# A change to a kernel

A Trainium2 kernel in Tile for eight cores. Each change is traced through the code before it is run; then its result is given, and at the end why.

## The inputs

From the reference program:

~~~python
D_MODEL = 1024
BATCH = 1
SEQ = 1024
DEPTH = 1
MEM_LEN = 256
C_CONV = D_MODEL
CONV_WIDTH = 31
SB_HEADS = 16
SB_HEAD_DIM = D_MODEL // SB_HEADS
D_ATT = SB_HEADS * SB_HEAD_DIM
N_BRANCHES = 2
D_IN = 2 * C_CONV + 3 * D_ATT + N_BRANCHES * D_MODEL
Q_BLOCK = 128
XA_HEADS = 4
XA_HEAD_DIM = D_MODEL // XA_HEADS
PEER_HEADS = 8
PEER_KEYS = 128
PEER_EXPERTS = PEER_KEYS * PEER_KEYS
PEER_QDIM = 256
PEER_HALF = PEER_QDIM // 2
PEER_TOPK = 16
TOK_BLOCK = 128
EPS = 1e-6
kernel_name = "hybrid_conv_stickbreak_peer_block"
_drawn_inputs = setup_float32
def setup_float32(seed: int = 0) -> dict:
    key = jax.random.key(0)
    ks = jax.random.split(key, 26)
    def nrm(k, shape, scale):
        return jax.random.normal(k, shape, jnp.float32) * scale
    def gain(k, shape):
        return 1.0 + 0.01 * jax.random.normal(k, shape, jnp.float32)
    L = DEPTH
    return {
        "x": nrm(ks[0], (BATCH, SEQ, D_MODEL), 1.0),
        "mem": nrm(ks[1], (BATCH, MEM_LEN, D_MODEL), 1.0),
        "norm_mix_g": gain(ks[2], (L, D_MODEL)),
        "w_in": nrm(ks[3], (L, D_MODEL, D_IN), D_MODEL ** -0.5),
        "b_gate": nrm(ks[4], (L, N_BRANCHES * D_MODEL), 0.1),
        "conv_dw_w": nrm(ks[5], (L, CONV_WIDTH, C_CONV), CONV_WIDTH ** -0.5),
        "conv_dw_b": nrm(ks[6], (L, C_CONV), 0.02),
        "conv_ln_g": gain(ks[7], (L, C_CONV)),
        "conv_ln_b": nrm(ks[8], (L, C_CONV), 0.02),
        "w_conv_out": nrm(ks[9], (L, C_CONV, D_MODEL), C_CONV ** -0.5),
        "w_attn_out": nrm(ks[10], (L, D_ATT, D_MODEL), D_ATT ** -0.5),
        "w_out": nrm(ks[11], (L, D_MODEL, D_MODEL), D_MODEL ** -0.5),
        "norm_xattn_g": gain(ks[12], (L, D_MODEL)),
        "norm_mem_g": gain(ks[13], (L, D_MODEL)),
        "w_xq": nrm(ks[14], (L, D_MODEL, D_MODEL), D_MODEL ** -0.5),
        "w_xkv": nrm(ks[15], (L, D_MODEL, 2 * D_MODEL), D_MODEL ** -0.5),
        "w_xo": nrm(ks[16], (L, D_MODEL, D_MODEL), D_MODEL ** -0.5),
        "norm_ffn_g": gain(ks[17], (L, D_MODEL)),
        "w_peer_q": nrm(ks[18], (L, D_MODEL, PEER_HEADS * PEER_QDIM), D_MODEL ** -0.5),
        "peer_sub_keys": nrm(ks[19], (L, 2, PEER_KEYS, PEER_HALF), PEER_HALF ** -0.5),
        "peer_u": nrm(ks[20], (L, PEER_EXPERTS, D_MODEL), D_MODEL ** -0.5),
        "peer_v": nrm(ks[21], (L, PEER_EXPERTS, D_MODEL), PEER_HEADS ** -0.5),
        "norm_final_g": gain(ks[22], (D_MODEL,)),
    }
def setup_float32(seed=0):
    import zlib
    import numpy as np
    out = dict(_drawn_inputs(seed))
    spreads = {}
    factors = {'norm_mix_g': 4.025,
     'conv_ln_g': 5.307,
     'conv_ln_b': 3.843,
     'norm_xattn_g': 8.0,
     'norm_mem_g': 8.0,
     'norm_ffn_g': 26.352,
     'norm_final_g': 31.792}
    for name, (base, spread) in spreads.items():
        noise = np.random.default_rng([zlib.crc32(name.encode()), seed]).standard_normal(out[name].shape)
        drawn = base * np.exp(spread * noise) if base else spread * noise
        out[name] = __import__('jax').numpy.asarray(drawn.astype(out[name].dtype))
    for name, factor in factors.items():
        out[name] = (out[name] * factor).astype(out[name].dtype)
    return out
def setup_inputs():
    return {k: jnp.asarray(v).astype(jnp.bfloat16) for k, v in setup_float32(0).items()}
~~~

## The kernel

This version passes the check below. Parts that the changes do not touch are left out, as marked.

~~~python
import random
import concourse.bass as bass
from concourse import mybir
from concourse.masks import make_identity
DT = mybir.dt
F32, BF, HF = DT.float32, DT.bfloat16, DT.float16
AL = mybir.AluOpType
AF = mybir.ActivationFunctionType
AX = mybir.AxisListType
RG = [list(range(8))]
CORES = ("core_a", "core_b", "hbm")
EPS = 1e-6
# ... lines 13 to 20 left out
NPE, NPO = 8, 6
LIFE = {
    "xn": (16384, 0, 0), "xh": (16384, 0, 2), "xl": (16384, 0, 2),
    "wq": (2048, 0, 1), "wk": (2048, 0, 1), "wv": (2048, 0, 1),
    "wa": (2048, 0, 1), "wg": (2048, 0, 1), "wc": (2048, 0, 2), "wt": (2048, 0, 2),
    "rbc": (4096, 0, 2), "diag": (NPE * 256, 0, 3),
    "memn": (4096, 0, 2), "wxk": (2048, 0, 2), "wxv": (2048, 0, 2),
    "mh": (4096, 2, 2), "ml": (4096, 2, 2), "kv32": (2048, 2, 2), "rmb": (1024, 2, 2),
    "kvs": (2048, 2, 4), "kvall": (16384, 4, 9),
    "t0": (4096, 1, 2), "t1": (4096, 1, 2), "t2": (4096, 1, 2),
    "qh": (2048, 1, 4), "ql": (2048, 1, 4), "kh": (2048, 1, 4), "kl": (2048, 1, 4),
    "vh": (2048, 1, 4), "vl": (2048, 1, 4),
    "b0": (4096, 2, 4), "b1": (4096, 2, 4), "c0": (4128, 2, 4), "c1": (4128, 2, 4),
    "w0": (2048, 2, 4), "w1": (2048, 2, 4), "w2": (2048, 2, 4), "w3": (2048, 2, 4),
# ... lines 35 to 58 stand in the diff
}
def _pack(order, limit):
    pos = {}
    for n in order:
        sz, s, e = LIFE[n]
        sz = (sz + 31) // 32 * 32
        busy = sorted((pos[m], pos[m] + (LIFE[m][0] + 31) // 32 * 32) for m in pos
# ... lines 66 to 85 left out
def kernel(tc, ins, outs):
    nc = tc.nc
    V, S, G, PE, SY = nc.vector, nc.scalar, nc.gpsimd, nc.tensor, nc.sync
    pid = nc.partition_id()
# ... lines 90 to 93 left out
    with tc.sbuf_pool(name="cst", bufs=1) as cp, tc.sbuf_pool(name="main", bufs=1) as mp, \
            tc.psum_pool(name="pb", bufs=3) as pb, tc.psum_pool(name="psm", bufs=2) as psm:
        def T(n, shape, dt):
            return mp.tile(shape, dt, name=n + "_t", tag=n, offset=pos[n])
        def big(dt=F32, w=1024):
            return pb.tile([128, w], dt, name="big", tag="big")
        def sm(dt=F32, w=512):
            return psm.tile([128, w], dt, name="sm", tag="sm")
# ... lines 102 to 107 left out
        def coll(*x):
            colls(x)
        A2A = "R p S f -> S p R f"
        AG = "R p f -> S p R f"
        def bc(ap, n):
            return ap.unsqueeze(1).to_broadcast([128, n, ap.shape[-1]])
        def bl_(ap, n):
            return ap.unsqueeze(2).to_broadcast([128, ap.shape[1], n])
        xn = T("xn", [128, 8, 1024], BF)
        vn0 = cp.tile([8, 128], BF, name="vn0")
        S.dma_start(out=vn0[:], in_=ins["norm_mix_g"][0].rearrange("(a b) -> a b", b=128))
# ... lines 119 to 132 left out
        wq = wslice("wq", 2048)
        wk = wslice("wk", 3072)
# ... lines 135 to 146 left out
        DWW, DWB, BG0, BG1, GMEM, GXA, GFFN, LNG, LNB, GFIN = 0, 31, 32, 33, 34, 42, 50, 58, 66, 74
        xo = T("xo", [128, 1024], BF)
        SY.dma_start(out=xo[:], in_=ins["x"][0, bass.ds(pid * 128, 128), :])
        memn = T("memn", [128, 2, 1024], BF)
        SY.dma_start(out=memn[:], in_=ins["mem"][0].rearrange("(a p) d -> p a d", p=128))
        wkv_ = ins["w_xkv"][0].rearrange("(k p) n -> p k n", p=128)
        wxk = T("wxk", [128, 8, 128], BF)
        SY.dma_start(out=wxk[:], in_=wkv_[:, :, bass.ds(pid * 128, 128)])
        wxv = T("wxv", [128, 8, 128], BF)
        SY.dma_start(out=wxv[:], in_=wkv_[:, :, bass.ds(pid * 128 + 1024, 128)])
        wc = wslice("wc", 5120)
        wt = wslice("wt", 6144)
        skn = cp.tile([128, 2, 128], BF, name="skn")
        SY.dma_start(out=skn[:], in_=ins["peer_sub_keys"][0].rearrange("a n c -> n a c"))
        def wfull(n, src):
            w = T(n, [128, 8, 1024], BF)
            SY.dma_start(out=w[:], in_=src.rearrange("(k p) n -> p k n", p=128))
            return w
        idf = cp.tile([128, 128], F32, name="idf")
        make_identity(nc, idf[:])
        idb = cp.tile([128, 128], BF, name="idb")
        V.tensor_copy(idb[:], idf[:])
        idh = cp.tile([128, 128], HF, name="idh")
        V.tensor_copy(idh[:], idf[:])
        onb = cp.tile([128, 128], BF, name="onb")
        V.memset(onb[:], 1.0 / 1024)
        zero = cp.tile([128, 1], F32, name="zero")
        V.memset(zero[:], 0.0)
        epsT = cp.tile([128, 1], F32, name="epsT")
        V.memset(epsT[:], EPS)
        msk = cp.tile([128, 128], BF, name="msk")
        V.memset(msk[:], 0.0)
        G.affine_select(out=msk[:], in_=msk[:], pattern=[[-1, 128]], compare_op=AL.is_gt, fill=-1e30, base=0, channel_multiplier=1)
        ioi = cp.tile([128, 128], DT.int32, name="ioi")
# ... lines 181 to 188 stand in the diff
        V.tensor_copy(gmx[:], pv[:, 0:8])
        xh = T("xh", [128, 8, 1024], HF)
        xl = T("xl", [128, 8, 1024], HF)
        for k in range(8):
            ps = sm(BF, 1024) if k % 2 else big(BF, 2048)
            for t in range(8):
                PE.transpose(ps[:, t * 128:(t + 1) * 128], xn[:, t, k * 128:(k + 1) * 128], idb[:])
            S.activation(xh[:, k, :], ps[:, 0:1024], AF.Copy, scale=gmx[:, k:k + 1])
            V.scalar_tensor_tensor(xl[:, k, :], ps[:, 0:1024], gmx[:, k:k + 1], xh[:, k, :], AL.mult, AL.subtract)
        ssq = cp.tile([128, 8], F32, name="ssq")
        junk = cp.tile([128, 1024], BF, name="junk")
        for t in range(8):
            S.activation(junk[:], xn[:, t, :], AF.Square, accum_out=ssq[:, t:t + 1])
        rst = cp.tile([128, 8], F32, name="rst")
        S.activation(rst[:], ssq[:], AF.Sqrt, scale=1.0 / 1024, bias=epsT[:])
        V.reciprocal(rst[:], rst[:])
        def gemm1(w, lo=True):
            ps = big()
            for hf in range(2):
                sl = slice(hf * 512, hf * 512 + 512)
                for k in range(8):
                    PE.matmul(ps[:, sl], w[:, k, :], xh[:, k, sl], start=(k == 0), stop=(k == 7 and not lo))
                    if lo:
                        PE.matmul(ps[:, sl], w[:, k, :], xl[:, k, sl], start=False, stop=(k == 7))
# ... lines 213 to 220 left out
        pv = sm(BF, 1024)
        PE.transpose(pv[:, 0:90], vn[:, :], idb[0:90, 0:90])
        vT = cp.tile([128, 90], F32, name="vT")
        V.tensor_copy(vT[:], pv[:, 0:90])
        rbc = T("rbc", [128, 1024], F32)
        for hf in range(2):
            pr = sm()
            for t in range(4):
                tt = hf * 4 + t
                PE.matmul(pr[:, t * 128:(t + 1) * 128], rst[:, tt:tt + 1].to_broadcast([128, 128]), idf[:], start=True, stop=True)
            S.activation(rbc[:, hf * 512:hf * 512 + 512], pr[:], AF.Copy)
# ... lines 232 to 245 stand in the diff
        S.activation(tg[:], tg[:], AF.Sigmoid)
        V.tensor_tensor(tg[:], tg[:], rbc[:], AL.mult)
        u = T("u", [128, 1056], HF)
        V.memset(u[:, 0:30], 0.0)
        u32 = T("u32", [128, 1056], F32)
# ... lines 251 to 258 stand in the diff
            for k in range(8):
                PE.matmul(pvv[:, sl], xh[:, k, sl], wv[:, k, :], start=(k == 0), stop=False)
                PE.matmul(pvv[:, sl], xl[:, k, sl], wv[:, k, :], start=False, stop=(k == 7))
        v32 = tmp()
        V.tensor_tensor(v32[:].rearrange("p (a b) -> p a b", b=128), pvv[:].rearrange("p (a b) -> p a b", b=128),
                        bl_(rst[:], 128), AL.mult)
        vh = T("vh", [128, 8, 128], HF)
        S.activation(vh[:].rearrange("p a b -> p (a b)"), v32[:], AF.Copy)
        vl = T("vl", [128, 8, 128], HF)
        G.tensor_tensor(vl[:].rearrange("p a b -> p (a b)"), v32[:], vh[:].rearrange("p a b -> p (a b)"), AL.subtract)
        Wc = wfull("Wc", ins["w_conv_out"][0])
        ps = sm(BF, 1024)
        for k in range(8):
            PE.transpose(ps[:, k * 128:(k + 1) * 128], xo[:, k * 128:(k + 1) * 128], idb[:])
        xT = T("xT", [128, 1024], BF)
        S.activation(xT[:], ps[:], AF.Copy)
        skT = cp.tile([128, 2, 128], BF, name="skT")
        ps = sm(BF, 1024)
        for a in range(2):
            PE.transpose(ps[:, a * 128:(a + 1) * 128], skn[:, a, :], idb[:])
        V.tensor_copy(skT[:].rearrange("p a b -> p (a b)"), ps[:, 0:256])
        kvs = T("kvs", [128, 1024], BF)
        def mem_a():
            mh = T("mh", [128, 8, 256], BF)
            ml = T("ml", [128, 8, 256], BF)
            for kk in range(2):
                ps = sm(BF, 1024)
                for k4 in range(4):
                    for a in range(2):
                        k = kk * 4 + k4
                        PE.transpose(ps[:, k4 * 256 + a * 128:k4 * 256 + a * 128 + 128], memn[:, a, k * 128:(k + 1) * 128], idb[:])
                for k4 in range(4):
# ... lines 291 to 301 left out
        def mem_b(mh, ml, rsm):
            prm = sm()
            for a in range(2):
                PE.matmul(prm[:, a * 128:(a + 1) * 128], rsm[:, a:a + 1].to_broadcast([128, 128]), idf[:], start=True, stop=True)
# ... lines 306 to 308 left out
            pk = sm()
            for k in range(8):
                PE.matmul(pk[:, 0:256], wxk[:, k, :], mh[:, k, :], start=(k == 0), stop=False)
                PE.matmul(pk[:, 0:256], wxk[:, k, :], ml[:, k, :], start=False, stop=(k == 7))
            V.tensor_tensor(kv32[:, 0, :], pk[:, 0:256], rmb[:], AL.mult)
            pk2 = sm()
            for a in range(2):
                for k in range(8):
                    PE.matmul(pk2[:, a * 128:(a + 1) * 128], mh[:, k, a * 128:(a + 1) * 128], wxv[:, k, :], start=(k == 0), stop=False)
                    PE.matmul(pk2[:, a * 128:(a + 1) * 128], ml[:, k, a * 128:(a + 1) * 128], wxv[:, k, :], start=False, stop=(k == 7))
            V.tensor_tensor(kv32[:, 1, :].rearrange("p (a b) -> p a b", b=128), pk2[:, 0:256].rearrange("p (a b) -> p a b", b=128),
                            bl_(rsm[:], 128), AL.mult)
            kvv = kvs[:].rearrange("p (a h n) -> p a h n", a=2, h=2)
            V.tensor_copy(kvv[:, :, 0, :], kv32[:])
            V.tensor_tensor(kvv[:, :, 1, :], kv32[:], kvv[:, :, 0, :], AL.subtract)
        snd1 = T("snd1", [128, 8, 3, 128], F32)
        def gate(gi, w, col):
            ps = gemm1(w, False)
            tg = tmp()
            V.tensor_tensor(tg[:], ps[:], rbc[:], AL.mult)
            S.activation(snd1[:, :, 1 + gi, :], tg[:].rearrange("p (a b) -> p a b", b=128), AF.Sigmoid, bias=vT[:, col:col + 1])
        ya = T("ya", [128, 1024], F32)
        yb = T("yb", [128, 1024], F32)
        yc = T("yc", [128, 1024], F32)
        def conv_v(j0, j1):
            for j in range(NPE + NPO + j0, min(31, NPE + NPO + j1)):
                wj = vT[:, DWW + j:DWW + j + 1]
                if j == NPE + NPO:
# ... lines 337 to 349 stand in the diff
                for j in range(NPE):
                    PE.matmul(ps[:, hf * 512:hf * 512 + 512], diag[:, j, :], u[:, j + hf * 512:j + hf * 512 + 512],
                              start=(j == 0), stop=(j == NPE - 1))
            return ps
        cts = []
        for n in range(2):
            c = T("c%d" % n, [128, 1032], F32)
            V.memset(c[:, 1024:1025], 1.0)
            cts.append(c)
        snd2 = T("snd2", [128, 8, 128], F32)
        HS = (slice(0, 64), slice(64, 128))
        def qk(i):
            n = 128 * (i + 1)
            qs = slice(i * 128, i * 128 + 128)
            zs = [big(), big()]
            for c0 in range(0, n, 512):
                c1 = min(n, c0 + 512)
                cs = slice(c0, c1)
                for m, (qq, kk) in enumerate(((qh, kh), (qh, kl), (ql, kh))):
                    for h in range(2):
                        PE.matmul(zs[h][:, cs], qq[HS[h], qs], kk[HS[h], cs], start=(m == 0), stop=(m == 2 and c1 < n))
            for h in range(2):
                PE.matmul(zs[h][:, n - 128:n], idb[:], msk[:], start=False, stop=True)
            return zs
        def chain(i, zs):
            n = 128 * (i + 1)
            ws = []
            for h in range(2):
                b = T("b%d" % h, [128, 1024], F32)
                S.activation(b[:, 0:n], zs[h][:, 0:n], AF.Sigmoid, scale=-0.125)
                c = cts[h]
# ... lines 381 to 387 stand in the diff
            n = 128 * (i + 1)
            wTs = []
            for h in range(2):
                pt = sm(HF, 1024)
                for j in range(i + 1):
                    PE.transpose(pt[:, j * 128:(j + 1) * 128], ws[h][:, j * 128:(j + 1) * 128], idh[:])
                wT = T("T%d" % h, [128, 1024], HF)
                S.activation(wT[:, 0:n], pt[:, 0:n], AF.Copy)
                wTs.append(wT)
            po = sm()
            for j in range(i + 1):
                for m, vv in enumerate((vh, vl)):
                    for h in range(2):
                        PE.matmul(po[HS[h], 0:128], vv[:, j, HS[h]], wTs[h][:, j * 128:(j + 1) * 128],
                                  start=(j == 0 and m == 0), stop=(j == i and m == 1))
            V.tensor_copy(snd2[:, i, :], po[:, 0:128])
        def un_load(e):
# ... lines 405 to 446 stand in the diff
        coll(rcv2[:], snd2[:], "rearrange", A2A)
        uT = T("uT", [128, 8, 2048], BF)
        def u_prep(e):
            un = uns[e]
            ps = sm(BF, 1024)
            for k in range(8):
                PE.transpose(ps[:, k * 128:(k + 1) * 128], un[:, k * 128:(k + 1) * 128], idb[:])
            o = uT[:, :, e * 128:(e + 1) * 128]
            i_ = ps[:].rearrange("p (a b) -> p a b", b=128)
            if e % 2:
                V.tensor_copy(o, i_)
            else:
# ... lines 459 to 483 stand in the diff
        yh = T("ah", [128, 8, 128], HF)
        V.tensor_copy(yh[:], y)
        ps = sm()
        colsum(yh[:], ps, slice(0, 128))
        colsum(ysq[:], ps, slice(128, 256))
        st = cp.tile([128, 3, 128], F32, name="st")
        V.tensor_copy(st[:, 0, :], ps[:, 0:128])
        V.tensor_tensor(st[:, 1, :], st[:, 0, :], st[:, 0, :], AL.mult)
# ... lines 492 to 590 stand in the diff
        ge = [T("ge%d" % h, [128, 16, 512], BF) for h in range(2)]
        def a_unit(n):
            h, e = n // 8, n % 8 * 2
            ps = big()
            for e2 in range(2):
                for k in range(8):
                    PE.matmul(ps[:, e2 * 512:e2 * 512 + 512], uT[:, k, (e + e2) * 128:(e + e2 + 1) * 128],
                              h3all[:, :, k, h * 64:h * 64 + 64], start=(k == 0), stop=(k == 7))
            S.activation(ge[h][:, e:e + 2, :].rearrange("p e t -> p (e t)"), ps[:], AF.Gelu_apprx_tanh)
        NA = 11
        for n in range(NA):
            a_unit(n)
        TV = cp.tile([128, 16, 16], F32, name="TV")
        TI = cp.tile([128, 16, 16], DT.uint32, name="TI")
        for g in range(16):
            V.max(TV[:, g, 0:8], sc[:, g, :])
            V.max_index(TI[:, g, 0:8], TV[:, g, 0:8], sc[:, g, :])
# ... lines 608 to 615 stand in the diff
        V.tensor_tensor(cand[:], TVv[:, :, 0, :].unsqueeze(3).to_broadcast([128, 8, 16, 16]),
                        TVv[:, :, 1, :].unsqueeze(2).to_broadcast([128, 8, 16, 16]), AL.add)
        BV = cp.tile([128, 8, 16], F32, name="BV")
        BI = cp.tile([128, 8, 16], DT.uint32, name="BI")
        for h in range(8):
            ch = cand[:, h].rearrange("p a b -> p (a b)")
            V.max(BV[:, h, 0:8], ch)
            V.max_index(BI[:, h, 0:8], BV[:, h, 0:8], ch)
            V.match_replace(ch, BV[:, h, 0:8], ch, -3e38)
            V.max(BV[:, h, 8:16], ch)
            V.max_index(BI[:, h, 8:16], BV[:, h, 8:16], ch)
        AR = cp.tile([128, 8, 16], DT.uint32, name="AR")
# ... lines 628 to 686 stand in the diff
                o = ge[h][:, e:e + 4, :].rearrange("p e (r t) -> p e r t", r=8)
                V.tensor_tensor(o, o, Gr[h][:, :, e:e + 4, :].rearrange("p r e t -> p e r t"), AL.mult)
        def v_part(h, q):
            snd = T("s%d%d" % (h, q), [128, 8, 4, 64], BF)
            for d2 in range(2):
                ps = big()
                for dd in range(2):
                    d = q * 4 + d2 * 2 + dd
                    for e in range(16):
                        PE.matmul(ps[:, dd * 512:dd * 512 + 512], Vw[:, e, d * 128:(d + 1) * 128], ge[h][:, e, :],
                                  start=(e == 0), stop=(e == 15))
                S.activation(snd[:, :, d2 * 2:d2 * 2 + 2, :].rearrange("p r d t -> p d r t"),
                             ps[:].rearrange("p (d r t) -> p d r t", d=2, r=8), AF.Copy)
            rc = T("r%d%d" % (h, q), [128, 8, 4, 64], BF)
            coll(rc[:].rearrange("p r d t -> p r (d t)"), snd[:].rearrange("p r d t -> p r (d t)"), "rearrange", A2A)
            return rc
        def finish(h, rcs):
            ps = sm()
            for q in range(2):
                for r in range(8):
                    PE.matmul(ps[:, q * 256:q * 256 + 256], idb[:], rcs[q][:, r, :, :].rearrange("p d t -> p (d t)"),
                              start=(r == 0), stop=(r == 7))
            x3 = T("x3%d" % h, [128, 8, 64], F32)
            V.tensor_tensor(x3[:], ps[:].rearrange("p (d t) -> p d t", t=64), x2[:, :, h * 64:h * 64 + 64], AL.add)
            sq = T("sq%d" % h, [128, 8, 64], BF)
            S.activation(sq[:], x3[:], AF.Square)
            xg_ = T("xg%d" % h, [128, 8, 64], F32)
            V.tensor_tensor(xg_[:], x3[:], bl_(vT[:, GFIN:GFIN + 8], 64), AL.mult)
            pf = sm()
            for d in range(8):
                PE.matmul(pf[0:64, 0:1], sq[:, d, :], onb[:, 0:1], start=(d == 0), stop=(d == 7))
# ... lines 718 to 720 left out
            pt = big()
# ... lines 722 to 737 left out
~~~

## The check

Each version is built for the chip and then run in the instruction-level simulator with its race detector on. The run must end, and the outputs must be finite and agree with the reference within bounds. A version can fail by a data race, a semaphore race, a deadlock, NaN or inf, wrong values, a read of memory that it has not written, or a refusal by the build. The simulator fills memory that was never written with NaN and refuses most reads of bytes that still belong to an earlier tile. Tile gives a tile its slot at its first write; tiles of one tag take their slots in the order in which the code first writes them, while other ready work may be reordered; a deadlock over slots is found when the kernel is built.

## Change 1, to the kernel above

~~~diff
--- before.py
+++ after.py
@@ -35,24 +35,25 @@
     "T0": (2048, 2, 4), "T1": (2048, 2, 4),
     "snd2": (4096, 2, 5), "u": (2112, 1, 3), "u32": (4224, 1, 3), "ya": (4096, 1, 3), "yb": (4096, 1, 3), "yc": (4096, 1, 3),
     "snd1": (12288, 2, 4), "rcv1": (12288, 4, 8), "rcv2": (4096, 5, 8),
-    "Wc": (16384, 1, 7), "Wa": (16384, 3, 8), "Wo": (16384, 3, 8),
-    "Wxq": (16384, 4, 9), "Wxo": (16384, 7, 10), "Wpq0": (16384, 8, 11), "Wpq1": (16384, 9, 11),
+    "Wc": (16384, 1, 7), "Wa": (16384, 2, 8), "Wo": (16384, 3, 8),
+    "Wxq": (16384, 4, 9), "Wxo": (16384, 7, 10),
     "xo": (2048, 0, 1), "xT": (2048, 1, 8),
-    "un0": (2048, 4, 6), "un1": (2048, 4, 6), "un2": (2048, 4, 6), "un3": (2048, 4, 6),
+    "un0": (2048, 4, 8), "un1": (2048, 4, 8), "un2": (2048, 4, 8), "un3": (2048, 4, 8),
     "uT": (32768, 5, 13),
     "k0": (4096, 5, 11), "k1": (4096, 5, 11), "k2": (4096, 5, 11), "k3": (4096, 5, 11),
-    "ah": (2048, 5, 10), "al": (2048, 5, 10), "bh": (2048, 7, 10), "bl": (2048, 7, 10),
+    "ah": (2048, 5, 11), "al": (2048, 5, 11), "bh": (2048, 7, 11), "bl": (2048, 7, 11),
     "x1": (4096, 8, 10), "p": (2048, 9, 10), "pT": (2048, 9, 10),
     "x2": (4096, 10, 16), "h3": (2048, 10, 11), "h3all": (16384, 10, 13),
-    "pq": (4096, 11, 12), "sc": (8192, 11, 12),
+    "wpo": (4096, 2, 3), "wpT": (4096, 3, 4), "Wps": (4096, 4, 9), "Wpa": (32768, 9, 11),
+    "sc": (8192, 11, 12),
     "Vw": (32768, 11, 15),
     "ge0": (16384, 12, 15), "ge1": (16384, 12, 15),
     "Gs0": (16384, 13, 14), "Gs1": (16384, 13, 14), "Gr0": (16384, 13, 15), "Gr1": (16384, 14, 15),
     "s00": (4096, 15, 16), "s01": (4096, 15, 16), "s10": (4096, 15, 16), "s11": (4096, 15, 16),
     "r00": (4096, 15, 16), "r01": (4096, 15, 16), "r10": (4096, 15, 16), "r11": (4096, 15, 16),
-    "cand": (8192, 12, 12), "eq1": (8192, 12, 12), "eq2": (8192, 12, 12),
-    "sel": (1536, 12, 13), "selT": (1536, 13, 13),
-    "oA0": (2048, 13, 13), "oA1": (2048, 13, 13), "oB0": (2048, 13, 13), "oB1": (2048, 13, 13),
+    "cand": (8192, 12, 12), "eq1": (4096, 12, 12), "eq2": (4096, 12, 12),
+    "sel": (768, 12, 13), "selT": (1536, 13, 13),
+    "oA0": (4096, 13, 13), "oA1": (4096, 13, 13), "oB0": (4096, 13, 13), "oB1": (4096, 13, 13),
     "x30": (2048, 15, 16), "x31": (2048, 15, 16), "xg0": (2048, 15, 16), "xg1": (2048, 15, 16),
     "sq0": (1024, 15, 16), "sq1": (1024, 15, 16),
     "os0": (2048, 15, 16), "os1": (2048, 15, 16), "oa0": (16384, 15, 16), "oa1": (16384, 15, 16),
@@ -181,8 +182,6 @@
         G.iota(ioi[:], [[1, 128]], base=0, channel_multiplier=0)
         ioh = cp.tile([128, 128], HF, name="ioh")
         V.tensor_copy(ioh[:], ioi[:])
-        io16 = cp.tile([128, 16], F32, name="io16")
-        V.tensor_copy(io16[:], ioi[:, 0:16])
         pv = sm(BF, 1024)
         PE.transpose(pv[:, 0:8], vn0[:, :], idb[0:8, 0:8])
         gmx = cp.tile([128, 8], F32, name="gmx")
@@ -232,14 +231,14 @@
         diag = T("diag", [128, NPE, 128], HF)
         for j in range(NPE):
             G.tensor_scalar(diag[:, j, :], idh[:], vT[:, DWW + j:DWW + j + 1], None, AL.mult)
-        def hilo(w, nh, nl):
+        def hilo(w, nh, nl, eng):
             ps = gemm1(w)
             q32 = tmp()
             V.tensor_tensor(q32[:], ps[:], rbc[:], AL.mult)
             h = T(nh, [128, 1024], BF)
             S.activation(h[:], q32[:], AF.Copy)
             l = T(nl, [128, 1024], BF)
-            G.tensor_tensor(l[:], q32[:], h[:], AL.subtract)
+            eng.tensor_tensor(l[:], q32[:], h[:], AL.subtract)
             return h, l
         tg = tmp()
         V.tensor_tensor(tg[:], psg[:], rbc[:], AL.mult)
@@ -251,8 +250,8 @@
         V.memset(u32[:, 0:30], 0.0)
         V.tensor_tensor(u32[:, 30:1054], psa[:], tg[:], AL.mult)
         S.activation(u[:, 30:1054], u32[:, 30:1054], AF.Copy)
-        qh, ql = hilo(wq, "qh", "ql")
-        kh, kl = hilo(wk, "kh", "kl")
+        qh, ql = hilo(wq, "qh", "ql", G)
+        kh, kl = hilo(wk, "kh", "kl", V)
         pvv = big()
         for t in range(8):
             sl = slice(t * 128, t * 128 + 128)
@@ -337,13 +336,33 @@
                     V.tensor_scalar(ya[:], u32[:, j:j + 1024], wj, vT[:, DWB:DWB + 1], AL.mult, AL.add)
                 else:
                     V.scalar_tensor_tensor(ya[:], u32[:, j:j + 1024], wj, ya[:], AL.mult, AL.add)
-        for j in range(NPE, NPE + NPO):
-            wj = vT[:, DWW + j:DWW + j + 1]
-            if j == NPE:
-                G.tensor_scalar(yb[:], u32[:, j:j + 1024], wj, None, AL.mult)
-            else:
-                G.tensor_scalar(yc[:], u32[:, j:j + 1024], wj, None, AL.mult)
-                G.tensor_tensor(yb[:], yb[:], yc[:], AL.add)
+        def conv_g(j0, j1):
+            for j in range(NPE + j0, min(NPE + NPO, NPE + j1)):
+                wj = vT[:, DWW + j:DWW + j + 1]
+                if j == NPE:
+                    G.tensor_scalar(yb[:], u32[:, j:j + 1024], wj, None, AL.mult)
+                else:
+                    G.tensor_scalar(yc[:], u32[:, j:j + 1024], wj, None, AL.mult)
+                    G.tensor_tensor(yb[:], yb[:], yc[:], AL.add)
+        wpo = T("wpo", [128, 8, 256], BF)
+        SY.dma_start(out=wpo[:], in_=ins["w_peer_q"][0].rearrange("(k p) n -> p k n", p=128)[:, :, bass.ds(pid * 256, 256)])
+        Wa = wfull("Wa", ins["w_attn_out"][0])
+        def wp_prep():
+            wpT = T("wpT", [128, 2, 1024], BF)
+            for g in range(2):
+                ps = sm(BF, 1024)
+                for k in range(8):
+                    PE.transpose(ps[:, k * 128:(k + 1) * 128], wpo[:, k, g * 128:(g + 1) * 128], idb[:])
+                S.activation(wpT[:, g, :], ps[:], AF.Copy)
+            Wps = T("Wps", [128, 8, 2, 128], HF)
+            for g in range(2):
+                for k4 in range(2):
+                    ps = sm()
+                    for k in range(4):
+                        PE.matmul(ps[:, k * 128:(k + 1) * 128], wpT[:, g, (k4 * 4 + k) * 128:(k4 * 4 + k + 1) * 128], skT[:, g, :],
+                                  start=True, stop=True)
+                    S.activation(Wps[:, k4 * 4:k4 * 4 + 4, g, :], ps[:].rearrange("p (a b) -> p a b", b=128), AF.Copy)
+            return Wps
         def conv_p():
             ps = big()
             for hf in range(2):
@@ -381,7 +400,7 @@
                 V.tensor_tensor_scan(c[:, 1024 - n:1024][:, ::-1], b[:, 0:n][:, ::-1],
                                      zero[:].to_broadcast([128, n]), 1.0, AL.mult, AL.add)
                 w = T("w%d" % (2 * (i % 2) + h), [128, 1024], HF)
-                V.tensor_tensor(w[:, 0:n], c[:, 1025 - n:1025], c[:, 1024 - n:1024], AL.subtract)
+                G.tensor_tensor(w[:, 0:n], c[:, 1025 - n:1025], c[:, 1024 - n:1024], AL.subtract)
                 ws.append(w)
             return ws
         def tp(i, ws):
@@ -405,42 +424,41 @@
             un = T("un%d" % (e % 4), [128, 1024], BF)
             SY.dma_start(out=un[:], in_=ins["peer_u"][0, e * 128:(e + 1) * 128, :])
             return un
-        mm = None
         prev = None
-        rcv1 = kvall = None
+        conv_g(0, 2)
         for i in reversed(range(8)):
             if i == 4:
-                Wa = wfull("Wa", ins["w_attn_out"][0])
                 Wo = wfull("Wo", ins["w_out"][0])
             ws = chain(i, qk(i))
             if i == 7:
                 mm = mem_a()
-                conv_v(0, 2)
+                conv_v(0, 3)
             if i == 6:
                 mem_b(*mm)
-                conv_v(2, 5)
+                conv_v(3, 7)
+                conv_g(2, 4)
             if i == 5:
                 gate(0, wc, BG0)
                 gate(1, wt, BG1)
-                conv_v(5, 8)
+                conv_v(7, 11)
+                conv_g(4, 6)
             if i == 4:
-                conv_v(8, 12)
-            if i == 3:
                 psc_ = conv_p()
-                conv_v(12, 17)
+                conv_v(11, 17)
             if prev is not None:
                 tp(i + 1, prev)
-            if i == 3:
+            if i == 4:
                 V.tensor_tensor(ya[:], ya[:], yb[:], AL.add)
                 V.tensor_tensor(snd1[:, :, 0, :], psc_[:].rearrange("p (a b) -> p a b", b=128),
                                 ya[:].rearrange("p (a b) -> p a b", b=128), AL.add)
-            if i == 2:
+            if i == 3:
+                Wps = wp_prep()
                 rcv1 = T("rcv1", [128, 8, 3, 128], F32)
                 kvall = T("kvall", [128, 8, 1024], BF)
                 colls((rcv1[:].rearrange("p r a f -> p r (a f)"), snd1[:].rearrange("p r a f -> p r (a f)"), "rearrange", A2A),
                       (kvall[:], kvs[:], "repeat", AG))
+                uns = [un_load(e) for e in range(4)]
                 Wxq = wfull("Wxq", ins["w_xq"][0])
-                uns = [un_load(e) for e in range(4)]
             prev = ws
         tp(0, prev)
         rcv2 = T("rcv2", [128, 8, 128], F32)
@@ -459,25 +477,34 @@
                 S.activation(o, i_, AF.Copy)
             if e + 4 < 16:
                 uns.append(un_load(e + 4))
-        def gemmT(W, acts):
+        HK = (slice(0, 4), slice(4, 8))
+        def gemmT(W, acts, mid=None):
             ps = big()
-            for d in range(8):
-                ds_ = slice(d * 128, d * 128 + 128)
-                m = [(k, a) for k in range(8) for a in acts]
-                for n_, (k, a) in enumerate(m):
-                    PE.matmul(ps[:, ds_], W[:, k, ds_], a[:, k, :], start=(n_ == 0), stop=(n_ == len(m) - 1))
+            for half in range(2):
+                for kc in range(2):
+                    for d in range(half * 4, half * 4 + 4):
+                        ds_ = slice(d * 128, d * 128 + 128)
+                        m = [(k, a) for k in range(kc * 4, kc * 4 + 4) for a in acts]
+                        for n_, (k, a) in enumerate(m):
+                            PE.matmul(ps[:, ds_], W[:, k, ds_], a[:, k, :], start=(kc == 0 and d % 4 == 0 and n_ == 0),
+                                      stop=(kc == 1 and d % 4 == 3 and n_ == len(m) - 1))
+                if half == 0 and mid is not None:
+                    mid()
             return ps
         def colsum(ap, ps, sl):
             for k in range(8):
                 PE.matmul(ps[:, sl], onb[:], ap[:, k, :], start=(k == 0), stop=(k == 7))
         def r3(ap):
             return ap.rearrange("p (a b) -> p a b", b=128)
-        def split(src, nh, nl, dt):
-            h = T(nh, [128, 8, 128], dt)
-            S.activation(h[:], src, AF.Copy)
-            l = T(nl, [128, 8, 128], dt)
-            V.tensor_tensor(l[:], src, h[:], AL.subtract)
-            return [h, l]
+        class Split:
+            def __init__(self, nh, nl, dt):
+                self.h = T(nh, [128, 8, 128], dt)
+                self.l = T(nl, [128, 8, 128], dt)
+            def put(self, src, k):
+                S.activation(self.h[:, k, :], src[:, k, :], AF.Copy)
+                V.tensor_tensor(self.l[:, k, :], src[:, k, :], self.h[:, k, :], AL.subtract)
+            def both(self):
+                return [self.h, self.l]
         y = rcv1[:, :, 0, :]
         ysq = T("k0", [128, 8, 128], BF)
         S.activation(ysq[:], y, AF.Square)
@@ -492,99 +519,122 @@
         V.tensor_tensor(st[:, 2, :], ps[:, 128:256], st[:, 1, :], AL.subtract)
         S.activation(st[:, 2, :], st[:, 2, :], AF.Sqrt, bias=epsT[:])
         V.reciprocal(st[:, 2, :], st[:, 2, :])
-        yc = T("k1", [128, 8, 128], F32)
-        V.tensor_tensor(yc[:], y, bc(st[:, 0, :], 8), AL.subtract)
-        V.tensor_tensor(yc[:], yc[:], bc(st[:, 2, :], 8), AL.mult)
+        ycn = T("k1", [128, 8, 128], F32)
+        V.tensor_tensor(ycn[:], y, bc(st[:, 0, :], 8), AL.subtract)
+        V.tensor_tensor(ycn[:], ycn[:], bc(st[:, 2, :], 8), AL.mult)
         sy = T("k2", [128, 8, 128], F32)
-        for k in range(8):
-            S.activation(sy[:, k, :], yc[:, k, :], AF.Silu, scale=vT[:, LNG + k:LNG + k + 1], bias=vT[:, LNB + k:LNB + k + 1])
-        sys_ = split(sy[:], "ah", "al", HF)
-        for e in range(16):
+        sp = Split("ah", "al", HF)
+        for c in HK:
+            for k in range(c.start, c.stop):
+                S.activation(sy[:, k, :], ycn[:, k, :], AF.Silu, scale=vT[:, LNG + k:LNG + k + 1], bias=vT[:, LNB + k:LNB + k + 1])
+            sp.put(sy, c)
+        pco = gemmT(Wc, sp.both())
+        gco = T("k3", [128, 8, 128], F32)
+        for c in HK:
+            V.tensor_tensor(gco[:, c, :], r3(pco[:])[:, c, :], rcv1[:, c, 1, :], AL.mult)
+        for e in range(8):
             u_prep(e)
-        pco = gemmT(Wc, sys_)
         Wxo = wfull("Wxo", ins["w_xo"][0])
-        gco = T("k3", [128, 8, 128], F32)
-        V.tensor_tensor(gco[:], r3(pco[:]), rcv1[:, :, 1, :], AL.mult)
-        Wpq = [wfull("Wpq0", ins["w_peer_q"][0][:, 0:1024])]
-        pao = gemmT(Wa, split(rcv2[:], "bh", "bl", HF))
+        sp = Split("bh", "bl", HF)
+        for c in HK:
+            sp.put(rcv2, c)
+        pao = gemmT(Wa, sp.both())
+        for e in range(8, 16):
+            u_prep(e)
         mix = T("k0", [128, 8, 128], F32)
-        V.tensor_tensor(mix[:], r3(pao[:]), rcv1[:, :, 2, :], AL.mult)
-        V.tensor_tensor(mix[:], mix[:], gco[:], AL.add)
+        sp = Split("ah", "al", HF)
+        for c in HK:
+            V.tensor_tensor(mix[:, c, :], r3(pao[:])[:, c, :], rcv1[:, c, 2, :], AL.mult)
+            V.tensor_tensor(mix[:, c, :], mix[:, c, :], gco[:, c, :], AL.add)
+            sp.put(mix, c)
         dump("mix", mix[:])
-        px = gemmT(Wo, split(mix[:], "ah", "al", HF))
+        px = gemmT(Wo, sp.both())
         x1 = T("x1", [128, 8, 128], F32)
-        V.tensor_tensor(x1[:], r3(px[:]), r3(xT[:]), AL.add)
+        xg = T("k1", [128, 8, 128], F32)
+        sq = T("k2", [128, 8, 128], BF)
+        sp = Split("bh", "bl", BF)
+        for c in HK:
+            V.tensor_tensor(x1[:, c, :], r3(px[:])[:, c, :], r3(xT[:])[:, c, :], AL.add)
+            V.tensor_tensor(xg[:, c, :], x1[:, c, :], bl_(vT[:, GXA:GXA + 8], 128)[:, c, :], AL.mult)
+            sp.put(xg, c)
+            S.activation(sq[:, c, :], x1[:, c, :], AF.Square)
         dump("x1", x1[:])
-        Wpq.append(wfull("Wpq1", ins["w_peer_q"][0][:, 1024:2048]))
-        def rmsT(x, n):
-            sq = T(n, [128, 8, 128], BF)
-            S.activation(sq[:], x, AF.Square)
+        Wpa = T("Wpa", [128, 8, 8, 256], HF)
+        coll(Wpa[:].rearrange("p r k n -> p r (k n)"), Wps[:].rearrange("p k g n -> p (k g n)"), "repeat", AG)
+        def rms_bc(sq):
             ps = sm()
             colsum(sq[:], ps, slice(0, 128))
             r = cp.tile([128, 128], F32, name="rms", tag="rms")
             S.activation(r[:], ps[:, 0:128], AF.Sqrt, bias=epsT[:])
             V.reciprocal(r[:], r[:])
             return r
-        xg = T("k1", [128, 8, 128], F32)
-        V.tensor_tensor(xg[:], x1[:], bl_(vT[:, GXA:GXA + 8], 128), AL.mult)
-        hl = split(xg[:], "bh", "bl", BF)
-        r1 = rmsT(x1[:], "k2")
-        pxq = gemmT(Wxq, hl)
+        r1 = []
+        pxq = gemmT(Wxq, sp.both(), mid=lambda: r1.append(rms_bc(sq)))
         xq = T("k3", [128, 8, 128], F32)
-        V.tensor_tensor(xq[:], r3(pxq[:]), bc(r1[:], 8), AL.mult)
-        xqh, xql = split(xq[:], "ah", "al", BF)
+        sp = Split("ah", "al", BF)
         psc = big()
-        for hh in range(4):
-            o = psc[:, hh * 256:(hh + 1) * 256]
-            for k2 in range(2):
-                k = hh * 2 + k2
-                PE.matmul(o, xqh[:, k, :], kvall[:, k, 0:256], start=(k2 == 0), stop=False)
-                PE.matmul(o, xql[:, k, :], kvall[:, k, 0:256], start=False, stop=False)
-                PE.matmul(o, xqh[:, k, :], kvall[:, k, 256:512], start=False, stop=(k2 == 1))
+        pxo = big()
         mx = cp.tile([128, 3, 4], F32, name="mx")
-        V.tensor_reduce(mx[:, 0, :], psc[:].rearrange("p (a b) -> p a b", b=256), AX.X, AL.max)
-        V.tensor_scalar(mx[:, 1, :], mx[:, 0, :], -1.0 / 16, None, AL.mult)
-        ex = T("k0", [128, 4, 256], F32)
-        for hh in range(4):
-            S.activation(ex[:, hh, :], psc[:, hh * 256:(hh + 1) * 256], AF.Exp, scale=1.0 / 16, bias=mx[:, 1, hh:hh + 1],
-                         accum_out=mx[:, 2, hh:hh + 1])
-        V.reciprocal(mx[:, 2, :], mx[:, 2, :])
-        p = T("p", [128, 4, 256], HF)
-        V.tensor_tensor(p[:], ex[:], bl_(mx[:, 2, :], 256), AL.mult)
-        ps = sm(HF, 1024)
-        for a in range(8):
-            PE.transpose(ps[:, a * 128:(a + 1) * 128], p[:, a // 2, (a % 2) * 128:(a % 2) * 128 + 128], idh[:])
+        ex = T("p", [128, 4, 256], HF)
         pT = T("pT", [128, 8, 128], HF)
-        V.tensor_copy(pT[:].rearrange("p a b -> p (a b)"), ps[:])
-        pxo = big()
-        for d in range(8):
-            o = pxo[:, d * 128:(d + 1) * 128]
-            for a in range(2):
-                PE.matmul(o, kvall[:, d, 512 + a * 128:640 + a * 128], pT[:, (d // 2) * 2 + a, :], start=(a == 0), stop=False)
-                PE.matmul(o, kvall[:, d, 768 + a * 128:896 + a * 128], pT[:, (d // 2) * 2 + a, :], start=False, stop=(a == 1))
         xoh = T("bh", [128, 8, 128], HF)
-        S.activation(xoh[:], r3(pxo[:]), AF.Copy)
+        for c in HK:
+            V.tensor_tensor(xq[:, c, :], r3(pxq[:])[:, c, :], bc(r1[0][:], 4), AL.mult)
+            sp.put(xq, c)
+            for hh in range(c.start // 2, c.stop // 2):
+                o = psc[:, hh * 256:(hh + 1) * 256]
+                for k2 in range(2):
+                    k = hh * 2 + k2
+                    PE.matmul(o, sp.h[:, k, :], kvall[:, k, 0:256], start=(k2 == 0), stop=False)
+                    PE.matmul(o, sp.l[:, k, :], kvall[:, k, 0:256], start=False, stop=False)
+                    PE.matmul(o, sp.h[:, k, :], kvall[:, k, 256:512], start=False, stop=(k2 == 1))
+                V.tensor_reduce(mx[:, 0, hh:hh + 1], o, AX.X, AL.max)
+                V.tensor_scalar(mx[:, 1, hh:hh + 1], mx[:, 0, hh:hh + 1], -1.0 / 16, None, AL.mult)
+                S.activation(ex[:, hh, :], o, AF.Exp, scale=1.0 / 16, bias=mx[:, 1, hh:hh + 1], accum_out=mx[:, 2, hh:hh + 1])
+                V.reciprocal(mx[:, 2, hh:hh + 1], mx[:, 2, hh:hh + 1])
+                dg = cp.tile([128, 128], HF, name="dg%d" % hh)
+                V.tensor_scalar(dg[:], idh[:], mx[:, 2, hh:hh + 1], None, AL.mult)
+                pt = sm()
+                for a in range(2):
+                    PE.matmul(pt[:, a * 128:(a + 1) * 128], ex[:, hh, a * 128:(a + 1) * 128], dg[:], start=True, stop=True)
+                V.tensor_copy(pT[:, hh * 2:hh * 2 + 2, :], r3(pt[:, 0:256]))
+                for d in (2 * hh, 2 * hh + 1):
+                    o = pxo[:, d * 128:(d + 1) * 128]
+                    for a in range(2):
+                        PE.matmul(o, kvall[:, d, 512 + a * 128:640 + a * 128], pT[:, hh * 2 + a, :], start=(a == 0), stop=False)
+                        PE.matmul(o, kvall[:, d, 768 + a * 128:896 + a * 128], pT[:, hh * 2 + a, :], start=False, stop=(a == 1))
+            S.activation(xoh[:, c, :], r3(pxo[:])[:, c, :], AF.Copy)
         px = gemmT(Wxo, [xoh])
         x2 = T("x2", [128, 8, 128], F32)
-        V.tensor_tensor(x2[:], r3(px[:]), x1[:], AL.add)
+        xg = T("k1", [128, 8, 128], F32)
+        sq = T("k2", [128, 8, 128], BF)
+        xgh = T("ah", [128, 8, 128], HF)
+        for c in HK:
+            V.tensor_tensor(x2[:, c, :], r3(px[:])[:, c, :], x1[:, c, :], AL.add)
+            S.activation(sq[:, c, :], x2[:, c, :], AF.Square)
+            V.tensor_tensor(xg[:, c, :], x2[:, c, :], bl_(vT[:, GFFN:GFFN + 8], 128)[:, c, :], AL.mult)
+            V.tensor_copy(xgh[:, c, :], xg[:, c, :])
         dump("x2", x2[:])
-        xg = T("k1", [128, 8, 128], F32)
-        V.tensor_tensor(xg[:], x2[:], bl_(vT[:, GFFN:GFFN + 8], 128), AL.mult)
-        r2 = rmsT(x2[:], "k2")
+        r2 = rms_bc(sq)
         h3 = T("h3", [128, 8, 128], HF)
         V.tensor_tensor(h3[:], xg[:], bc(r2[:], 8), AL.mult)
         h3all = T("h3all", [128, 8, 8, 128], HF)
         coll(h3all[:].rearrange("p r k t -> p r (k t)"), h3[:].rearrange("p k t -> p (k t)"), "repeat", AG)
-        pq = T("pq", [128, 16, 128], HF)
-        for a in range(2):
-            ps = gemmT(Wpq[a], [h3])
-            S.activation(pq[:, a * 8:(a + 1) * 8, :], r3(ps[:]), AF.Copy)
+        pr2 = sm()
+        for k in range(8):
+            PE.matmul(pr2[:, 0:1], sq[:, k, :], onb[:, 0:1], start=(k == 0), stop=(k == 7))
+        r2t = cp.tile([128, 1], F32, name="r2t")
+        S.activation(r2t[:], pr2[:, 0:1], AF.Sqrt, bias=epsT[:])
+        V.reciprocal(r2t[:], r2t[:])
         sc = T("sc", [128, 16, 128], F32)
         for a in range(2):
             ps = big()
-            for g in range(8):
-                PE.matmul(ps[:, g * 128:(g + 1) * 128], pq[:, a * 8 + g, :], skT[:, g % 2, :], start=True, stop=True)
-            S.activation(sc[:, a * 8:(a + 1) * 8, :], r3(ps[:]), AF.Copy)
+            for r in range(4):
+                for k in range(8):
+                    PE.matmul(ps[:, r * 256:(r + 1) * 256], xgh[:, k, :], Wpa[:, a * 4 + r, k, :], start=(k == 0), stop=(k == 7))
+                if r % 2:
+                    g0 = a * 8 + (r - 1) * 2
+                    S.activation(sc[:, g0:g0 + 4, :], r3(ps[:, (r - 1) * 256:(r + 1) * 256]), AF.Copy, scale=r2t[:])
         dump("sc", sc[:])
         Vw = T("Vw", [128, 16, 1024], BF)
         SY.dma_start(out=Vw[:], in_=ins["peer_v"][0].rearrange("(e p) d -> p e d", p=128))
@@ -608,8 +658,8 @@
             V.match_replace(sc[:, g, :], TV[:, g, 0:8], sc[:, g, :], -3e38)
             V.max(TV[:, g, 8:16], sc[:, g, :])
             V.max_index(TI[:, g, 8:16], TV[:, g, 8:16], sc[:, g, :])
-        TF = cp.tile([128, 16, 16], F32, name="TF")
-        G.tensor_copy(TF[:], TI[:])
+        TF = cp.tile([128, 16, 16], HF, name="TF")
+        V.tensor_copy(TF[:], TI[:])
         cand = T("cand", [128, 8, 16, 16], F32)
         TVv = TV[:].rearrange("p (h a) k -> p h a k", a=2)
         TFv = TF[:].rearrange("p (h a) k -> p h a k", a=2)
@@ -628,59 +678,73 @@
         BR = cp.tile([128, 8, 16], DT.uint32, name="BR")
         V.tensor_scalar(AR[:], BI[:], 4, None, AL.logical_shift_right)
         V.tensor_scalar(BR[:], BI[:], 15, None, AL.bitwise_and)
-        ARf = cp.tile([128, 8, 16], F32, name="ARf")
-        BRf = cp.tile([128, 8, 16], F32, name="BRf")
-        V.tensor_copy(ARf[:], AR[:])
-        V.tensor_copy(BRf[:], BR[:])
-        sel = T("sel", [128, 3, 128], F32)
+        sel = T("sel", [128, 3, 128], HF)
         shp = [128, 8, 16, 16]
-        for a, rk in enumerate((ARf, BRf)):
-            eng = V if a == 0 else G
-            eq = T("eq%d" % (a + 1), shp, F32)
-            V.tensor_tensor(eq[:], rk[:].unsqueeze(3).to_broadcast(shp),
-                              io16[:].unsqueeze(1).unsqueeze(1).to_broadcast(shp), AL.is_equal)
-            eng.tensor_tensor(eq[:], eq[:], TFv[:, :, a, :].unsqueeze(2).to_broadcast(shp), AL.mult)
-            V.tensor_reduce(sel[:, a, :], eq[:].rearrange("p h k a -> p (h k) a"), AX.X, AL.add)
-        gt = sel[:, 2, :].rearrange("p (h k) -> p h k", k=16)
-        V.tensor_tensor(gt, BV[:], BV[:, :, 0:1].to_broadcast([128, 8, 16]), AL.subtract)
-        S.activation(gt, gt, AF.Exp)
+        for a, rk in enumerate((AR, BR)):
+            rp = cp.tile([128, 128, 2], HF, name="rp%d" % a)
+            V.tensor_copy(rp[:], rk[:].rearrange("p h k -> p (h k)").unsqueeze(2).to_broadcast([128, 128, 2]))
+            eq = T("eq%d" % (a + 1), [128, 128, 16], HF)
+            b4 = [128, 128, 8, 2]
+            V.tensor_tensor(eq[:].rearrange("p n (a b) -> p n a b", b=2), rp[:].unsqueeze(2).to_broadcast(b4),
+                            ioh[:, 0:16].rearrange("p (a b) -> p a b", b=2).unsqueeze(1).to_broadcast(b4), AL.is_equal)
+            e4 = eq[:].rearrange("p (h k) a -> p h k a", h=8)
+            V.tensor_tensor(e4, e4, TFv[:, :, a, :].unsqueeze(2).to_broadcast(shp), AL.mult)
+            for wd in (8, 4, 2):
+                V.tensor_tensor(eq[:, :, 0:wd], eq[:, :, 0:wd], eq[:, :, wd:2 * wd], AL.add)
+            V.tensor_tensor(sel[:, a, :], eq[:, :, 0], eq[:, :, 1], AL.add)
+        gt = cp.tile([128, 8, 16], F32, name="gt")
+        V.tensor_tensor(gt[:], BV[:], BV[:, :, 0:1].to_broadcast([128, 8, 16]), AL.subtract)
+        S.activation(gt[:], gt[:], AF.Exp)
         gs = cp.tile([128, 8], F32, name="gs")
-        V.tensor_reduce(gs[:], gt, AX.X, AL.add)
+        V.tensor_reduce(gs[:], gt[:], AX.X, AL.add)
         V.reciprocal(gs[:], gs[:])
-        V.tensor_tensor(gt, gt, bl_(gs[:], 16), AL.mult)
+        V.tensor_tensor(sel[:, 2, :].rearrange("p (h k) -> p h k", k=16), gt[:], bl_(gs[:], 16), AL.mult)
         dump("sel", sel[:])
-        ps = sm()
+        ps = sm(HF, 1024)
         for a in range(3):
-            PE.transpose(ps[:, a * 128:(a + 1) * 128], sel[:, a, :], idf[:])
-        selT = T("selT", [128, 3, 128], F32)
-        V.tensor_copy(selT[:].rearrange("p a b -> p (a b)"), ps[:, 0:384])
+            PE.transpose(ps[:, a * 128:(a + 1) * 128], sel[:, a, :], idh[:])
+        selT = T("selT", [128, 384, 2], HF)
+        V.tensor_copy(selT[:], ps[:, 0:384].unsqueeze(2).to_broadcast([128, 384, 2]))
         Gs = [T("Gs%d" % h, [128, 128, 64], HF) for h in range(2)]
         Gr = []
+        NT = 16
+        b4 = [128, NT, 64, 2]
+        iob = ioh[:].rearrange("p (a b) -> p a b", b=2).unsqueeze(1).to_broadcast(b4)
         def g_unit(n):
-            t0 = n * 8
-            oA = T("oA%d" % (n % 2), [128, 8, 128], HF)
-            oB = T("oB%d" % (n % 2), [128, 8, 128], HF)
-            for j in range(8):
-                t = t0 + j
-                V.tensor_scalar(oA[:, j, :], ioh[:], selT[:, 0, t:t + 1], None, AL.is_equal)
-                V.tensor_scalar(oB[:, j, :], ioh[:], selT[:, 1, t:t + 1], selT[:, 2, t:t + 1], AL.is_equal, AL.mult)
-            ps = big()
-            for j in range(8):
-                PE.matmul(ps[:, j * 128:(j + 1) * 128], oB[:, j, :], oA[:, j, :], start=True, stop=True)
-            o = Gs[n // 8][:, :, t0 % 64:t0 % 64 + 8].rearrange("p i t -> p t i")
-            S.activation(o, r3(ps[:]), AF.Copy)
+            t0 = n * NT
+            oA = T("oA%d" % (n % 2), [128, NT, 64, 2], HF)
+            oB = T("oB%d" % (n % 2), [128, NT, 64, 2], HF)
+            def row(a):
+                return selT[:, a * 128 + t0:a * 128 + t0 + NT, :].unsqueeze(2).to_broadcast(b4)
+            V.tensor_tensor(oB[:], iob, row(1), AL.is_equal)
+            if n < 4 and n % 2 == 0:
+                G.tensor_tensor(oB[:, 0:8], oB[:, 0:8], row(2)[:, 0:8], AL.mult)
+                V.tensor_tensor(oB[:, 8:16], oB[:, 8:16], row(2)[:, 8:16], AL.mult)
+            else:
+                V.tensor_tensor(oB[:], oB[:], row(2), AL.mult)
+            V.tensor_tensor(oA[:], iob, row(0), AL.is_equal)
+            for j0 in range(0, NT, 8):
+                ps = big()
+                for j in range(8):
+                    PE.matmul(ps[:, j * 128:(j + 1) * 128], oB[:, j0 + j, :, :].rearrange("p a b -> p (a b)"),
+                              oA[:, j0 + j, :, :].rearrange("p a b -> p (a b)"), start=True, stop=True)
+                o = Gs[t0 // 64][:, :, (t0 + j0) % 64:(t0 + j0) % 64 + 8].rearrange("p i t -> p t i")
+                S.activation(o, r3(ps[:]), AF.Copy)
         def g_coll(h):
             g = T("Gr%d" % h, [128, 8, 16, 64], HF)
             coll(g[:].rearrange("p r i t -> p r (i t)"), Gs[h][:].rearrange("p (s i) t -> p s (i t)", s=8), "rearrange", A2A)
             Gr.append(g)
         n = NA
-        for g in range(8):
+        for g in range(4):
+            g_unit(g)
             if n < 16:
                 a_unit(n)
                 n += 1
-            g_unit(g)
         g_coll(0)
-        for g in range(8, 16):
+        while n < 16:
+            a_unit(n)
+            n += 1
+        for g in range(4, 8):
             g_unit(g)
         def weigh(h):
             for e in range(0, 16, 4):
~~~

### Trace

1. Hunks in order.
 (a) LIFE: `Wa` from 2, `un*` to 8, `ah..bl` to 11; `Wpq*`, `pq` go; `wpo`, `wpT`, `Wps`, `Wpa` come; `eq*`, `sel` shrink; `oA*`, `oB*` double.
 (b) `io16` goes.
 (c) `hilo` takes an engine.
 (d) `conv_g`, the `wpo` load, an early `Wa`, `wp_prep`.
 (e) `w` in `chain` moves to GpSimd.
 (f) The attention loop is rescheduled.
 (g) `gemmT` walks bank halves and K halves; `Split` replaces `split`.
 (h) Mix, cross-attention and scores work in halves; `dg`, `Wpa`, `xgh`, `r2t` are new.
 (i) Selection becomes fp16 with an add tree; `selT` is doubled pairwise.
 (j) `g_unit` takes 16 tokens; the interleave with `a_unit` changes.

2. Sizes against LIFE. `wpo` 8*256*2 = 4096; `wpT` 2*1024*2 = 4096; `Wps` 8*2*128*2 = 4096; `Wpa` 8*8*256*2 = 32768; `eq` 128*16*2 = 4096; `sel` 3*128*2 = 768; `selT` 384*2*2 = 1536; `oA` 16*64*2*2 = 4096; `ex` under tag `p` 4*256*2 = 2048. All agree.

3. Does space run out? Phase 2 is the fullest. `xh`, `xl`, `wc`, `wt`, `rbc`, `diag`, the memory tiles and `kvs` make 64512. `t*` 12288 and q/k/v 12288 give 89088. `b,c,w,T` 28736, `snd2` 4096, `u..yc` 18624 and `snd1` 12288 give 152832. `Wc`, `Wa` 32768, `xT` 2048 and `wpo` 4096 give 191744. The visible `cst` tiles, with `vn` taken as 256, come to about 15776, so 207520 against about 212992 usable on the Trainium skill's SBUF page. That leaves 5472 bytes for unseen tiles and packing gaps. Phase 13 holds 186624 and phase 7 186368. The packer's limit is left out; the sum fits, with a modest margin.

4. Do the new lifetimes cover the uses? `Wa` is loaded before the loop and may cover phase 0–1 tiles (`xn`, `wq`, `wv`, `xo`); their reads all precede it. `wpo` is last read in `wp_prep` at i=3, before `rcv1`, `kvall` and the `un` loads of phase 4. `Wps` may cover `wpo`, but both `wpT` copies come first. `Wpa` starts at 9, after the last reads of `rcv1`, `Wa`, `Wo`, `un*` and `xT`. Its source `Wps` lives to 9, so they are disjoint. `xgh` under `ah` and `sq` under `k2` are read by the score matmuls and `pr2` in phase 11, now covered.

5. Convolution. `conv_g` runs j = 8,9; then 10,11; then 12,13: all six. `conv_v` runs 14–16, 17–20, 21–24, then `min(31, 31)` gives 25–30: all seventeen. Both finish in code before `V.tensor_tensor(ya[:], ya[:], yb[:], AL.add)` at i=4. Could the later `yc` rebind the closure's name? It is renamed `ycn`, and the calls come earlier anyway.

6. The GpSimd lines in `chain` and `hilo` read `c`, `q32` and `h`, all SBUF, and write SBUF. No PSUM operand reaches GpSimd.

7. PSUM slots at i=4: `qk(4)` takes two `big`, `conv_p` the third. `qk(3)` waits for the sigmoids of i=4, which depend on nothing later. No cycle. In cross-attention `pxq`, `psc`, `pxo` fill the three slots; the next `gemmT` waits for `pxq`, whose last reader is the second `xq` product, before it in code. `rms_bc` and `pt` use `sm`, each evacuated at once.

8. `gemmT` flags. Half 0 covers d=0..3, 4*128 fp32 = 2048 bytes, exactly one bank. `start` is true only for kc=0, d=0, n_=0. Does d=1 without a start add onto old data? The Trainium skill's PSUM page says `first_mm` clears the bits of the whole bank on the written quadrants, and that a matmul without it overwrites where the bit is clear. So d=1..3 overwrite at their first write, and kc=1 adds. Half 1 repeats this in the second bank at d=4. An old-style start per d would have cleared the bits of open groups between kc=0 and kc=1; the flag avoids that. Could a later d be issued before the start? All `d` of one kc in one half need the same `W`, the same `a` halves and the same slot, and PE pairs on one bank of one tile keep queue order. In PSUM `mid()` writes only an `sm` bank.

9. `Split` halves. First half: `sp.put(sy, slice(0,4))` writes `h[:,0:4]`, `l[:,0:4]`; kc=0 reads k 0..3. Second half fills 4..7 for kc=1. Both puts are written before `gemmT`. Reused tags: `ah` for `mix` follows the `Wc` gemm, `bh` for `xg` the `Wa` gemm, `k3` for `xq` the last read of `gco`, `bh` for `xoh` the whole `Wxq` gemm.

10. Softmax. For hh=0, `o` is columns 0:256 and the three products over k=0,1 form one closed group. hh=1 starts in the same bank and clears bits only; the data of hh=0 stay. Reads of hh=0 against PE writes of hh=1 in that bank are two engines on one tile, which get ordered. `dg` = diag(1/sum), so `ex.T @ dg` gives [mem, tok] normalised per token, stored at `hh*2+a`. `pxo` for d=2hh, 2hh+1 reads those same slots. Each `mx` column is written before it is read. exp is at most 1 and 1/sum at least 1/256, safe in fp16.

11. Scores. Core `pid` holds columns `pid*256`, one head with both halves. `wpT[:, g, ·]` is [c, d] and `skT[:, g, :]` is [c, key], so `Wps` is [d, k, g, key]. Gathered, `Wpa[:, r, k, :]` gives 256 columns per head. In `sc`, a=0, r=1 yields g0=0 (groups 0–3), r=3 yields 4; a=1, r=3 yields 12–15. `r2t` is per token: `sq[:, k, :]` as stationary against `onb[:, 0:1]` yields [tok, 1]. Scaling after the product equals normalising before. Rounding moves from `h3` and `pq` to `xgh` and `Wps`, of the same fp16 order.

12. Selection. `rp` as [128,128,1,2] and the iota as [128,1,8,2] both broadcast to [128,128,8,2]. Is the fp16 add tree a low-precision accumulation? It consists of `tensor_tensor` adds, with no reduce, and each row has one nonzero integer below 128, so it is exact. `gs` still reduces in F32. The transpose has fp16 source, identity and PSUM tile. The PSUM page allows VectorE reads of any dtype, so the `selT` copy is legal.

13. `g_unit`. n=0: t0=0, `row(1)` is `selT[:, 128:144, :]`; n=3: t0=48, last slice 56:64 of `Gs[0]`; n=4: t0=64 goes to `Gs[1]`; n=7: t0=112, slices 48:56 and 56:64. All 128 tokens are written. For n=0,2 GpSimd multiplies oB tokens 0:8 and V 8:16, disjoint and SBUF. `a_unit` runs n=11..14 in the loop and 15 in the `while`, so `ge` is complete.

14. SY queue: four `un` loads, then `Wxq`; later loads 4..11, `Wxo`, 12..15. Load e+4 waits for `u_prep(e)`, whose inputs are earlier loads. Likely no cycle.

15. Weighing. No fault was found. The riskiest access is the accumulation without a start in `gemmT`, closed by `start=(kc == 0 and d % 4 == 0 and n_ == 0)` with the bank-wide clear. What remains is the unseen packing limit in phase 2 and small shifts in top-k rounding. The forecast is a pass.

Verdict before the run: it passes the check (chance of passing: 80 in 100).

### Result

The version passed the check.

## Why change 1 passed

A near version deadlocked:

~~~text
concourse.bass_interp.DeadlockException: Deadlock detected!
Tile un0_t_1748 (needed by I-1749, InstDMACopy from kernel.py::425) is waiting for a slot of tag 'un0' of pool 'main' (bufs=1); live tiles on the bytes of that tag's free slots: Wxo_t_1601.
Tile un1_t_1760 (needed by I-1761, InstDMACopy from kernel.py::425) is waiting for a slot of tag 'un1' of pool 'main' (bufs=1); live tiles on the bytes of that tag's free slots: Wxo_t_1601.
Tile un2_t_1772 (needed by I-1773, InstDMACopy from kernel.py::425) is waiting for a slot of tag 'un2' of pool 'main' (bufs=1); live tiles on the bytes of that tag's free slots: Wxo_t_1601.
[cut]
~~~

From that version to this one:

~~~diff
--- before.py
+++ after.py
@@ -39,5 +39,5 @@
     "Wxq": (16384, 4, 9), "Wxo": (16384, 7, 10),
     "xo": (2048, 0, 1), "xT": (2048, 1, 8),
-    "un0": (2048, 4, 6), "un1": (2048, 4, 6), "un2": (2048, 4, 6), "un3": (2048, 4, 6),
+    "un0": (2048, 4, 8), "un1": (2048, 4, 8), "un2": (2048, 4, 8), "un3": (2048, 4, 8),
     "uT": (32768, 5, 13),
     "k0": (4096, 5, 11), "k1": (4096, 5, 11), "k2": (4096, 5, 11), "k3": (4096, 5, 11),
@@ -487,6 +487,6 @@
                         m = [(k, a) for k in range(kc * 4, kc * 4 + 4) for a in acts]
                         for n_, (k, a) in enumerate(m):
-                            PE.matmul(ps[:, ds_], W[:, k, ds_], a[:, k, :], start=(kc == 0 and n_ == 0),
-                                      stop=(kc == 1 and n_ == len(m) - 1))
+                            PE.matmul(ps[:, ds_], W[:, k, ds_], a[:, k, :], start=(kc == 0 and d % 4 == 0 and n_ == 0),
+                                      stop=(kc == 1 and d % 4 == 3 and n_ == len(m) - 1))
                 if half == 0 and mid is not None:
                     mid()
~~~

It could most easily have broken at the split of the expert transposes. `Wxo = wfull("Wxo", ins["w_xo"][0])` now stands after `u_prep` 0 to 7, and `u_prep` 8 to 11 still call `un_load(e + 4)` for tiles 12 to 15. The `un` tiles therefore stay in use past the first write of `Wxo`. LIFE gives `Wxo` phases 7 to 10. `"un0": (2048, 4, 8)` and its three siblings overlap it, so `_pack` may not give them common bytes.

The near version ended them at 6. Its message shows `un0_t_1748`, `un1_t_1760` and `un2_t_1772` waiting on bytes held by live `Wxo_t_1601`. Likely the cycle closes through the `sm` tag: `Wxo` is freed by its gemm, which needs `xoh`, hence the `pt` tiles, which take `sm` slots after the `u_prep` tiles that need those loads. The message does not name that half. The rule on slots is from the check.

The other difference, not run there, is in the `start` and `stop` flags of `gemmT`, among them `start=(kc == 0 and d % 4 == 0 and n_ == 0)`. By the Trainium skill's PSUM page, a start per `d` would clear the bits of the other open groups in the bank, and the `kc=1` products of three of each four would overwrite their `kc=0` sums.

On a chip. No chip run of this version is shown, and a pass in the simulator leaves that open.

The trace in hindsight. The forecast was right. Step 8 closed the accumulation risk soundly, and even foresaw the near version's per-`d` start. The deadlock risk was closed only in part: step 14 placed `Wxo` between loads 11 and 12, but neither it nor step 4 compared the `un` lifetime, 4 to 8, with `Wxo` from 7, which is what keeps the order harmless.

Step 12: "each row has one nonzero integer" should be at most one, since key index 0 leaves none; the add tree stays exact.

The sums of step 3 recount: 207520, 5472, 186624 and 186368. Its packing gaps rested on left-out lines; the pass settles them, and also the doubt about top-k rounding.

To carry over. When a change moves a load or a consumer in a kernel whose tiles share bytes by declared lifetimes, compare each moved tile's declared span with that of every tile first written between its uses.
